# Modulated transformer layer with two gated FFNs, retention and windowed attention

A Trainium2 kernel in Tile, and a series of changes to it. Each change is traced through the code, then its result is given.

The kernel runs one layer over 256 tokens: modulation vectors from `w_ada`, a first gated FFN, retention beside windowed attention, a second FFN and a final norm. The first 16 gate and up chunks of FFN1 are built in four groups of `k` columns (2, 4, 6 and 4), so that matmuls start before all modulation columns exist; `visit` adds one group to a chunk's two PSUM banks and `to_parts` moves finished sums to SBUF. The two `stay` chunks of each group but the last keep their banks and open the next group, which walks the chunks in reverse. Weights are split into a high F32R part and a remainder, and `products` adds three matmul terms. SP issues its loads in code order, and outside the `ORDERED` blocks and the `issue_after` edges Tile orders the rest by data dependencies and by the slots of each tag.

## The inputs

The reference program's inputs, by name, type and shape:

~~~text
x: float32 [1, 256, 2048]
c: float32 [1, 2048]
w_ada: float32 [1, 2048, 18432]
b_ada: float32 [1, 18432]
norm_ffn1: float32 [1, 2048]
w_ffn1_gu: float32 [1, 2048, 11264]
w_ffn1_down: float32 [1, 5632, 2048]
norm_mix: float32 [1, 2048]
w_in: float32 [1, 2048, 13312]
w_ret_branch: float32 [1, 2048, 2048]
w_swa_branch: float32 [1, 2048, 2048]
w_out: float32 [1, 2048, 2048]
sinks: float32 [1, 32]
norm_ffn2: float32 [1, 2048]
w_ffn2_gu: float32 [1, 2048, 11264]
w_ffn2_down: float32 [1, 5632, 2048]
norm_final: float32 [2048]
~~~

## The kernel

This version passes the check below. Parts that the changes do not touch are left out, as marked.

~~~python
from contextlib import ExitStack
import numpy as np
import concourse.bass as bass
import concourse.tile as tile
from concourse import mybir
from concourse._compat import with_exitstack
F32 = mybir.dt.float32
F32R = mybir.dt.float32r
U16 = mybir.dt.uint16
AF = mybir.ActivationFunctionType
ALU = mybir.AluOpType
AX = mybir.AxisListType
PSUM = bass.MemoryType.PSUM
P = 128
S = 256
D = 2048
DFF = 5632
NT = S // P
KD = D // P
KF = DFF // P
CH = 512
KB = 4
EPS = 1e-6
RAWS = 4
EARLY = 8
RH, RDK, RDV = 8, 128, 256
QH, KVH, HD = 32, 8, 64
O_RQ, O_RK, O_RV, O_RG = 0, 1024, 2048, 4096
O_SQ, O_SK, O_SV, O_GR, O_GS = 6144, 8192, 8704, 9216, 11264
C_ID = 0
C_COS = C_ID + P
C_SIN = C_COS + NT * 64
C_MASK = C_SIN + NT * 64
C_DEC = C_MASK + 3 * P
C_END = C_DEC + RH * 2 * P
def constants():
    f = np.float32
    half = RDK // 2
    inv = f(1.0) / (f(10000.0) ** (np.arange(half, dtype=f) / f(half)))
    ang = (np.arange(S, dtype=f)[:, None] * inv[None, :]).astype(f)
    cos = np.cos(ang.astype(np.float64)).astype(f).reshape(NT, P, half)
    sin = np.sin(ang.astype(np.float64)).astype(f).reshape(NT, P, half)
    i = np.arange(P)
    causal = np.where(i[None, :] <= i[:, None], 0.0, -1e30).astype(f)
    before = np.where(i[None, :] > i[:, None], 0.0, -1e30).astype(f)
    lg = np.log(1.0 - 2.0 ** (-5.0 - np.arange(RH, dtype=np.float64)))
    dq = i[None, :] - i[:, None]
    dec = np.zeros((P, RH, 2, P))
    for h in range(RH):
        dec[:, h, 0] = np.where(dq >= 0, np.exp(lg[h] * np.maximum(dq, 0)), 0.0)
        dec[:, h, 1] = np.exp(lg[h] * (dq + P))
    dec *= RDK**-0.5
    return np.ascontiguousarray(
        np.concatenate(
            [
                np.eye(P),
                cos.transpose(1, 0, 2).reshape(P, -1),
                sin.transpose(1, 0, 2).reshape(P, -1),
                causal,
                before,
                causal,
                dec.reshape(P, -1),
            ],
            axis=1,
        ).astype(f)
    )
@with_exitstack
def layer_kernel(
    ctx: ExitStack,
    tc: tile.TileContext,
    x,
# ... lines 72 to 79 left out
    w_ret_branch,
    w_swa_branch,
    w_out,
    sinks,
    norm_ffn2,
    w_ffn2_gu,
    w_ffn2_down,
    norm_final,
    consts,
    x_t,
    out,
):
    nc = tc.nc
    ctx.enter_context(tc.manual_schedule(engines={mybir.EngineType.SP}))
    b_ada = b_ada[0]
    one = ctx.enter_context(tc.tile_pool(name="one", bufs=1))
    raws = ctx.enter_context(tc.tile_pool(name="raws", bufs=RAWS))
    wsp = ctx.enter_context(tc.tile_pool(name="wsp", bufs=3))
    asp = ctx.enter_context(tc.tile_pool(name="asp", bufs=2))
    slots = ctx.enter_context(tc.tile_pool(name="slots", bufs=4))
    tmp = ctx.enter_context(tc.tile_pool(name="tmp", bufs=5))
    flat = ctx.enter_context(tc.tile_pool(name="flat", bufs=3))
    back = ctx.enter_context(tc.tile_pool(name="back", bufs=4))
    two = ctx.enter_context(tc.tile_pool(name="two", bufs=2))
    psa = ctx.enter_context(tc.tile_pool(name="psa", bufs=4, space=PSUM))
    psm = ctx.enter_context(tc.tile_pool(name="psm", bufs=2, space=PSUM))
    psd = ctx.enter_context(tc.tile_pool(name="psd", bufs=2, space=PSUM))
    HALF = -0.5
    uid = [0]
    def nm(s):
        uid[0] += 1
        return f"{s}_{uid[0]}"
    def acc_bank():
        return psa.tile([P, CH], F32, tag="acc", name=nm("pa"))
    def bank():
        return psm.tile([P, CH], F32, tag="ps", name=nm("ps"))
    def side_bank():
        return psd.tile([P, CH], F32, tag="pd", name=nm("pd"))
    def t512():
        return tmp.tile([P, CH], F32, tag="t512", name=nm("t"))
    def a512():
        return t512()
    def slot():
        return slots.tile([P, KD * S], F32, tag="slot", name=nm("slot"))
    def small(n, tag):
        return two.tile([P, n], F32, tag=tag, name=nm(tag))
    small_c = one.tile([P, C_DEC], F32, tag="small_c", name="small_c")
    ident = small_c[:, C_ID : C_ID + P]
    c_row = one.tile([P, D], F32, tag="row", name="c_row")[0:1, :]
    nc.sync.dma_start(c_row, c)
    b_rows = b_ada.rearrange("(k p) -> k p", p=P)
    rows = t512()
    def small_loads():
        nc.scalar.dma_start(ident, consts[:, C_ID : C_ID + P])
        nc.scalar.dma_start(rows[:, P : 2 * P], b_rows[:P])
        nc.scalar.dma_start(rows[:KD, :P], norm_ffn1[0].rearrange("(k p) -> k p", p=P))
        for i, src in enumerate((norm_mix, norm_ffn2)):
            nc.gpsimd.dma_start(
                rows[i * KD : (i + 1) * KD, 3 * P :], src[0].rearrange("(k p) -> k p", p=P)
            )
        nc.gpsimd.dma_start(rows[: 9 * KD - P, 2 * P : 3 * P], b_rows[P:])
    x_sb = one.tile([P, NT, D], F32, tag="x", name="x_sb")
    eps = one.tile([P, 1], F32, tag="eps", name="eps")
    nc.vector.memset(eps, EPS)
    ones = t512()[0:1, :P]
    nc.vector.memset(ones, 1.0)
    sink_b = one.tile([P, QH], F32, tag="sink", name="sink_b")
    cact = one.tile([P, D], F32, tag="cact", name="cact")
    def spread(j):
        pt = acc_bank()
        nc.tensor.matmul(pt, ones, c_row[:, j * CH : (j + 1) * CH], start=True, stop=True)
        nc.scalar.activation(cact[:, j * CH : (j + 1) * CH], pt, AF.Silu)
    gains = one.tile([P, 3, KD], F32, tag="gains", name="gains")
    bcols = one.tile([P, 9, KD], F32, tag="bcols", name="bcols")
    all_b = bcols.rearrange("p m k -> p (m k)")
    def columns_first():
        pt = bank()
        nc.tensor.transpose(pt[:, :KD], rows[:KD, :P], ident[:KD, :KD])
        nc.tensor.transpose(pt[:, P : 2 * P], rows[:, P : 2 * P], ident)
        nc.scalar.mul(gains[:, 0, :], pt[:, :KD], HALF)
        nc.scalar.copy(all_b[:, :P], pt[:, P : 2 * P])
    def columns_rest():
        pt = bank()
        n, at = 2 * KD, 9 * KD - P
        with tc.issue_after(newest[-1]):
            nc.tensor.transpose(pt[:, :n], rows[:n, 3 * P :], ident[:n, :n])
            nc.tensor.transpose(
                pt[:, P : P + at], rows[:at, 2 * P : 3 * P], ident[:at, :at]
            )
        nc.vector.tensor_copy(gains[:, 1:, :].rearrange("p g k -> p (g k)"), pt[:, :n])
        nc.vector.tensor_copy(all_b[:, P:], pt[:, P : P + at])
        for m in (4, 7):
            nc.vector.tensor_scalar_add(bcols[:, m, :], bcols[:, m, :], 1.0)
    modc = one.tile([P, 9, KD], F32, tag="modc", name="modc")
    AQ = 4
    def ada_load(m, k, w, loads=1):
        src = w_ada[(m * KD + k) * P : (m * KD + k + 1) * P, :]
        for i in range(loads):
            at = slice(i * D // loads, (i + 1) * D // loads)
            nc.sync.dma_start(w[:, at], src[:, at])
    def ada_pass(k, w, sums, q, passes=AQ):
        at = slice(q * D // passes, (q + 1) * D // passes)
        nc.vector.tensor_tensor_reduce(
# ... lines 183 to 186 left out
            scalar=0.0,
            op0=ALU.mult,
            op1=ALU.add,
            accum_out=sums[:, k, q : q + 1],
        )
    def ada_sums():
        return two.tile([P, KD, AQ], F32, tag="sums", name=nm("sums"))
    def ada_end(m, ks, sums, i=None, passes=AQ):
        dest = modc[:, m, ks]
        if passes > 1:
            nc.vector.tensor_reduce(
                out=dest, in_=sums[:, ks, :passes], axis=AX.X, op=ALU.add
            )
            nc.vector.tensor_add(dest, dest, bcols[:, m, ks])
        else:
            nc.vector.tensor_add(dest, sums[:, ks, 0], bcols[:, m, ks])
        if i is not None:
            nc.vector.tensor_mul(dest, dest, gains[:, i, ks])
    def raw_row():
        raw = raws.tile([P, KB, CH], F32, tag="raw", name=nm("raw"))
        return raw.rearrange("p k n -> p (k n)")
    def two_rows(both=None):
        both = slot() if both is None else both
        turn = [both[:, :D], both[:, D:]]
        def place():
            turn.append(turn.pop(0))
            return turn[-1]
        return place
    def conditioning(outputs, place, behind):
        tiles = [(m, k) for m, _, _ in outputs for k in range(KD)]
        held = {}
        step = 0
        for m, gain, row in outputs:
            sums = ada_sums()
            for k in range(KD):
                for q in range(AQ):
                    for i in range(step // AQ, min((step + pace["ahead"]) // AQ + 1, len(tiles))):
                        if i not in held:
                            held[i] = place()
                            ada_load(*tiles[i], held[i])
                    if behind is not None and step < 2 * AQ:
                        with tc.issue_after(behind.ins):
                            ada_pass(k, held[step // AQ], sums, q)
                    else:
                        ada_pass(k, held[step // AQ], sums, q)
                    step += 1
                    if k == KD - 1 and q == AQ - 1:
                        ada_end(m, slice(0, KD), sums, gain)
                        if row is not None:
                            gate_out(m, row)
                    yield
    def gate_out(m, row):
        ps = bank()
        nc.tensor.transpose(ps[:KD, :P], modc[:, m, :], ident)
        flat = t512()[:KD, :P]
        nc.scalar.mul(flat, ps[:KD, :P], row)
        nc.gpsimd.dma_start(gate_d[m // 3].rearrange("(k p) -> k p", p=P), flat)
    def gate_row():
        return one.tile([P, D], F32, tag="row", name=nm("row"))
    gate_d = [tc.dram_tile([D], F32, name=f"gate_d{i}") for i in range(3)]
    def gate_load(row, m):
        return nc.gpsimd.dma_start(row, gate_d[m // 3][None, :].broadcast_to([P, D]))
    pace = {"steps": iter(()), "rate": 0.0, "due": 0.0, "behind": None}
    def set_pace(outputs, halves, place, ahead):
        assert next(pace["steps"], None) is None
        pace["steps"] = conditioning(outputs, place, pace["behind"])
        pace["rate"] = len(outputs) * KD * AQ / halves
        pace["due"] = 0.0
        pace["ahead"] = ahead
    def tick():
        pace["due"] += pace["rate"]
        while pace["due"] >= 1.0:
            pace["due"] -= 1.0
            next(pace["steps"], None)
    turns = []
    def turn_step():
        for one_turn in list(turns):
            if next(one_turn, turns) is turns:
                turns.remove(one_turn)
    def soon(one_turn):
        next(one_turn)
        turns.append(one_turn)
    side = []
    def step():
        while side:
            try:
                next(side[0])
                break
            except StopIteration:
                side.pop(0)
    def load(w, kb, c0):
        raw = raws.tile([P, KB, CH], F32, tag="raw", name=nm("raw"))
        nc.sync.dma_start(raw, w[c0 // CH, :, kb * KB : (kb + 1) * KB, :])
        return raw
    def products(banks, ah, al, wh, wl, starts, ends, halves=range(NT)):
        n = ah.shape[1]
        parts = ((ah, wh), (al, wh), (ah, wl))
        for i, (act, weights) in enumerate(parts):
            for j in range(n):
                for t in halves:
                    product = nc.tensor.matmul(
                        banks[t],
                        act[:, j, t * P : (t + 1) * P],
                        weights[:, j, :],
                        start=starts and i == 0 and j == 0,
                        stop=ends and i == 2 and j == n - 1,
                    )
        newest.append(product.ins)
        del newest[:-1]
    def split(pool, tag, src, n, hi_engine="act"):
        k = src.shape[1]
        hi = pool.tile([P, 2, n], F32R, tag=tag + "h", name=nm(tag + "h"))[:, :k, :]
        lo = pool.tile([P, 2, n], F32R, tag=tag + "l", name=nm(tag + "l"))[:, :k, :]
        cast.append(nc.scalar.copy(hi, src).ins)
        del cast[:-1]
        low.append(nc.vector.tensor_sub(lo, src, hi.bitcast(F32)).ins)
        del low[:-1]
        return hi, lo
    cast, low, newest = [], [], []
    def pair_tile():
        return asp.tile([P, 2, CH], F32, tag="a", name=nm("a"))
    class Held:
        def __init__(self):
            self.hi = one.tile([P, KD, S], F32R, tag="hh", name=nm("hh"))
            self.lo = one.tile([P, KD, S], F32R, tag="hl", name=nm("hl"))
        def pair(self, k2):
            return self.hi[:, 2 * k2 : 2 * k2 + 2, :], self.lo[:, 2 * k2 : 2 * k2 + 2, :]
    class Whole:
        def __init__(self, tiles):
            self.tiles = tiles
        def pair(self, k2, home=None):
# ... lines 318 to 320 left out
            if home is None:
                both = pair_tile()
                home = [both[:, i].bitcast(F32R) for i in range(2)]
            hi, lo = (one_half.rearrange("p (k s) -> p k s", k=2) for one_half in home)
            nc.scalar.copy(hi, v)
            nc.vector.tensor_sub(lo, v, hi.bitcast(F32))
            return hi, lo
    class Kept(Whole):
        def __init__(self, tiles, home):
            super().__init__(tiles)
            self.home = home.rearrange("p i (h n) -> p (i h) n", h=2)
            self.made = {}
        def pair(self, k2, home=None):
            if k2 < 4:
                return super().pair(k2, home)
            if k2 not in self.made:
                both = self.home[:, k2 - 4, :].rearrange("p (i n) -> p i n", i=2)
                self.made[k2] = super().pair(k2, [both[:, i] for i in range(2)])
            return self.made[k2]
    def gemm_part(act, w, col0s, banks, kb, KT, ahead=None, close=None):
        pairs = [act.pair(kb * 2 + h) for h in range(2)]
        for i, c0 in enumerate(col0s):
            raw = None if ahead else load(w, kb, c0)
            for h in range(2):
                if ahead:
                    wh, wl = ahead[h]
                else:
                    wh, wl = split(wsp, "w", raw[:, 2 * h : 2 * h + 2, :], CH)
                ah, al = pairs[h]
                ends = kb * KB + 2 * h + 2 == KT or (i == close and h == 1)
                products(banks[i], ah, al, wh, wl, kb + h == 0, ends)
                tick()
            turn_step()
    def gemm(act, w, col0s, KT=KD, ahead=None):
        banks = [[acc_bank() for _ in range(NT)] for _ in col0s]
        for kb in range(KT // KB):
            gemm_part(act, w, col0s, banks, kb, KT, None if kb else ahead)
            step()
        return banks
    def home_tile():
        return slots.tile([P, 2, KD * P], F32R, tag="slot", name=nm("home"))
    def views_of(home):
        return [home[:, i].rearrange("p (k n) -> p k n", n=CH) for i in range(2)]
    def home_views():
        return views_of(home_tile())
    def at_first_use(make):
        made = []
        def get():
            if not made:
                made.append(make())
            return made[0]
        return get
# ... lines 373 to 383 left out
    def weight_by_parts(w, kb, c0, home=None):
        raw = load(w, kb, c0)
        made = {}
        def high(h):
            if home is None:
                made[h] = [
                    wsp.tile([P, 2, CH], F32R, tag=tag, name=nm(tag)) for tag in ("wh", "wl")
# ... lines 391 to 395 left out
        def low(h):
            hi, lo = made[h]
            pace["behind"] = nc.vector.tensor_sub(
                lo, raw[:, 2 * h : 2 * h + 2, :], hi.bitcast(F32)
            )
        return high, low, made
    def transpose_to(dest, src_of, n, ps=None):
        ps = ps or bank()
        for j in range(n):
            nc.tensor.transpose(ps[:, j * P : (j + 1) * P], src_of(j), ident)
        nc.any.tensor_copy(dest, ps[:, : n * P])
    def words(t):
        return t.bitcast(U16).rearrange("p (n i) -> p n i", i=2)
    def turn_by_dma(dest, src, pool=flat, tag="flat"):
        held = {}
        def apart():
            planes = pool.tile([P, CH], F32, tag=tag, name=nm("flat"))
            planes = planes.bitcast(U16).rearrange("p (i n) -> p i n", i=2)
            with tc.issue_after(cast[-1]):
                for i in range(2):
                    nc.scalar.copy(planes[:, i, :], words(src)[:, :, i])
            held["planes"] = planes
        def turn():
            turned = back.tile([P, 2, KB, P], U16, tag="back", name=nm("back"))
            nc.sync.dma_start_transpose(
                turned.rearrange("p i k n -> p (i k) n"),
                held["planes"].rearrange("p i n -> p (i n)"),
            )
            held["turned"] = turned
        into = dest.bitcast(U16).rearrange("p k (s i) -> p k s i", i=2)
        def together():
            with tc.issue_after(cast[-1]):
                for i in range(2):
                    nc.scalar.copy(into[:, :, :, i], held["turned"][:, i])
# ... lines 430 to 442 left out
    def flat_tile():
        return flat.tile([P, CH], F32, tag="flat", name=nm("flat"))
    def square_sum(dest, src, unread=side_bank):
        nc.scalar.activation(unread(), src, AF.Square, accum_out=dest)
    def root_table():
        nc.scalar.activation(small(1, "root"), eps, AF.Abs_reciprocal_sqrt)
# ... lines 449 to 457 left out
    class Root:
        def __init__(self, ssq, t):
            self.base = mean_of_three(ssq, t)
            self.last = ssq[:, t * 4 + 3 : t * 4 + 4]
            self.r, self.v, self.q = (small(1, tag) for tag in ("rs1", "var", "rq1"))
        def root(self):
            nc.scalar.activation(
                self.r, self.last, AF.Abs_reciprocal_sqrt, bias=self.base, scale=1.0 / D
            )
        def mean(self):
            nc.vector.tensor_scalar(
                out=self.v, in0=self.last, scalar1=1.0 / D, scalar2=self.base,
                op0=ALU.mult, op1=ALU.add,
            )
        def near(self):
            nc.vector.scalar_tensor_tensor(
                out=self.q, in0=self.v, scalar=self.r, in1=self.r, op0=ALU.mult, op1=ALU.mult
            )
        def nearer(self):
            nc.vector.scalar_tensor_tensor(
                out=self.r, in0=self.q, scalar=-3.0, in1=self.r, op0=ALU.add, op1=ALU.mult
            )
        def all(self):
            for piece in (self.root, self.mean, self.near, self.nearer):
                piece()
            return self.r
    def modulated(h, k, src, m_shift):
        nc.scalar.activation(
            h, src, AF.Identity,
            bias=modc[:, m_shift, k : k + 1], scale=modc[:, m_shift + 1, k : k + 1],
        )
    def parts_of_h(held, k, h):
        h = h.rearrange("p (k s) -> p k s", s=S)
        nc.scalar.copy(held.hi[:, k : k + 2, :], h)
        nc.vector.tensor_sub(held.lo[:, k : k + 2, :], h, held.hi[:, k : k + 2, :].bitcast(F32))
    def add_gated(bank, t, c0, gate, ssq):
        y = t512()
        xs = x_sb[:, t, c0 : c0 + CH]
# ... lines 496 to 500 left out
        square_sum(ssq[:, t * 4 + ci : t * 4 + ci + 1], xs)
    def later(work, then=None, quick=False):
        (a0, t0, m0), (a1, t1, m1) = work
        order = [a0, a1, None, None, None, t0, t1, None, m0]
# ... lines 505 to 531 left out
    def later_at_once(work):
        for which, steps in enumerate((4, 1, 0)):
            for parts in work:
                parts[which]()
            for _ in range(steps):
                yield
    def swiglu_up(banks_g, banks_u, tiles, ci, parts=None, by_dma=False):
        k0 = ci * KB
        dest = tiles[k0 // KD].rearrange("p (k s) -> p k s", s=S)
# ... lines 541 to 561 left out
    def ffn_up(held, w, tiles, first, bg=None, turned=(), ahead=None):
        for ci in range(first, DFF // CH):
            bg = bg or gemm(held, w, [ci * CH])[0]
            bu = gemm(held, w, [DFF + ci * CH], ahead=ahead)[0]
            swiglu_up(bg, bu, tiles, ci, by_dma=ci in turned)
            bg = ahead = None
    ORDERED = {mybir.EngineType.PE, mybir.EngineType.DVE, mybir.EngineType.Activation}
    def spare_of(held):
        return [
            t[:, KD // 2 :, :].rearrange("p (k a) s -> p k (a s)", a=2)
            for t in (held.hi, held.lo)
        ]
    def down_product(act, w, gate, KT, spare, before, after, parted=False):
# ... lines 575 to 588 left out
        with tc.manual_schedule(engines=ORDERED):
# ... lines 590 to 594 left out
            def place(kb, h):
# ... lines 596 to 602 left out
                return [back.tile([P, CH], F32R, tag="back", name=nm("back")) for _ in range(2)]
# ... lines 604 to 656 left out
            def gated(t):
                y[t] = t512()
                nc.vector.tensor_mul(y[t], banks[1][t], gate[:, c0 : c0 + CH])
            def added(t):
                xs = x_sb[:, t, c0 : c0 + CH]
                nc.vector.tensor_add(xs, xs, y[t])
            def squared(t):
                square_sum(
                    ssq[:, t * 4 + 3 : t * 4 + 4], x_sb[:, t, c0 : c0 + CH], flat_tile
                )
# ... lines 667 to 671 left out
    ORDER = """
# ... lines 673 to 680 left out
    ON_ACT = (2, 3, 3, 3, 2, 3, 3, 3)
# ... lines 682 to 686 left out
        def before():
            wt = weight(w, 0, c0, home_views())
            for h in range(2):
                parts[0, h] = wt(h)
# ... lines 691 to 697 left out
            def norm(t, kb):
                xn[t, kb] = flat_tile()
                xs = x_sb[:, t, kb * CH : (kb + 1) * CH]
                nc.vector.tensor_scalar(
                    out=xn[t, kb], in0=xs, scalar1=roots[t].r, scalar2=HALF,
                    op0=ALU.mult, op1=ALU.mult,
                )
            def turn(t, kb):
                ps[t, kb] = bank(), side_bank()
                for j in range(KB):
                    js = slice(j * P, (j + 1) * P)
                    to = ps[t, kb][j >= ON_ACT[t * 4 + kb]]
                    nc.tensor.transpose(to[:, js], xn[t, kb][:, js], ident)
# ... lines 711 to 730 left out
            def of_held(t, kb):
                ks, ts = slice(kb * KB, (kb + 1) * KB), slice(t * P, (t + 1) * P)
                h4 = hs[t, kb].rearrange("p (k s) -> p k s", s=P)
                return h4, held.hi[:, ks, ts], held.lo[:, ks, ts]
            def high(t, kb):
                h4, hi, _ = of_held(t, kb)
                nc.scalar.copy(hi, h4)
            def low(t, kb):
                h4, hi, lo = of_held(t, kb)
                nc.vector.tensor_sub(lo, h4, hi.bitcast(F32))
            def head(t, kb, h):
                if not banks:
                    banks.extend(acc_bank() for _ in range(NT))
                k2 = kb * 2 + h
                products(
                    banks, *held.pair(k2), *parts[kb, h], k2 == 0, 2 * k2 + 2 == KD, [t]
                )
# ... lines 748 to 772 left out
    behind = [[back.tile([P, CH], F32, tag="back", name=nm("back")) for _ in range(NT)] for _ in range(2)]
    def part_of(n):
        if n < 2:
            return behind[n]
        if n >= 14:
            return [beside[n - 14][:, t, :] for t in range(NT)]
        at = ((n - 2) % 4) * NT * CH
        return [part[(n - 2) // 4][:, at + t * CH : at + (t + 1) * CH] for t in range(NT)]
    early = [ada_sums() for _ in range(2)]
    rows_of = {}
    def place(m, k):
        if k < 1:
            rows_of[m, k] = raw_row()
        else:
            ring.append(ring.pop(0))
            rows_of[m, k] = ring[-1]
        ada_load(m, k, rows_of[m, k], 2 if k < 2 else 1)
    firsts = (2 * EARLY - 1, 2 * EARLY - 2)
    def first_tile(i, k):
        n = firsts[i]
        c0 = (n % 2) * DFF + (n // 2) * CH
        at = 2 * i + k
        nc.sync.dma_start(first_raw[:, at, :], gu[c0 // CH, :, k, :])
    for t in range(NT):
        nc.sync.dma_start(x_sb[:, t, :], x[0, t * P : (t + 1) * P, :])
    small_loads()
    place(1, 0)
    place(0, 0)
    first_raw = raws.tile([P, KB, CH], F32, tag="raw", name=nm("raw"))
# ... lines 802 to 809 left out
    def square(t, ci, on_act):
        dest = ssq[:, t * 4 + ci : t * 4 + ci + 1]
        xs = x_sb[:, t, ci * CH : (ci + 1) * CH]
        if on_act:
            square_sum(dest, xs, flat_tile)
            return
        nc.vector.tensor_tensor_reduce(
            out=flat_tile(), in0=xs, in1=xs, scale=1.0, scalar=0.0,
            op0=ALU.mult, op1=ALU.add, accum_out=dest,
        )
    def turned_x(k0):
        xn = [t512()[:, : 2 * P] for _ in range(NT)]
        for t in range(NT):
            nc.scalar.mul(xn[t], x_sb[:, t, k0 * P : (k0 + 2) * P], r[:, t : t + 1])
        turned = [bank()[:, :S] for _ in range(2)]
        for i in range(2):
            for t in range(NT):
                nc.tensor.transpose(
                    turned[i][:, t * P : (t + 1) * P], xn[t][:, i * P : (i + 1) * P], ident
                )
        return turned
    TURNED = 6
    root_row = []
    def roots_in_rows():
        root_row.append(one.tile([P, D], F32, tag="row", name="root_row")[:, :S])
        diag = t512()
        for t in range(NT):
            nc.scalar.mul(diag[:, t * P : (t + 1) * P], ident, r[:, t : t + 1])
        full = flat_tile()[:, :P]
        nc.gpsimd.memset(full, 1.0)
        rows_ps = bank()
        with tc.issue_after(newest[-1]):
            nc.tensor.matmul(rows_ps[:, :S], full, diag[:, :S], start=True, stop=True)
        nc.scalar.copy(root_row[0], rows_ps[:, :S])
    def normed_columns(k0):
        xt = t512()
        both = xt.rearrange("p (k s) -> p k s", s=S)
        nc.sync.dma_start(both, x_t[k0 : k0 + 2].rearrange("k p s -> p k s"))
        nc.gpsimd.tensor_tensor(
            out=both, in0=both, in1=root_row[0][:, None, :].broadcast_to([P, 2, S]), op=ALU.mult
        )
        return [xt[:, i * S : (i + 1) * S] for i in range(2)]
    def group(ks, passes=2):
        for k0 in ks[::2]:
            srcs = normed_columns(k0) if k0 >= TURNED else None
            for k in (k0, k0 + 1):
                for m in (1, 0):
                    if (m, k) not in rows_of:
                        place(m, k)
                    for q in range(passes):
                        ada_pass(k, rows_of[m, k], early[m], q, passes)
                    yield
            for m in (1, 0):
                ada_end(m, slice(k0, k0 + 2), early[m], 0 if m else None, passes)
            h = t512()
            for i, src in enumerate(srcs or turned_x(k0)):
                modulated(h[:, i * S : (i + 1) * S], k0 + i, src, 0)
            parts_of_h(held, k0, h)
    banks, moved = {}, set()
    for n, one_bank in zip(firsts, (acc_bank, side_bank)):
        banks[n] = [one_bank() for _ in range(NT)]
    def end_of(m, k):
        dest = modc[:, m, k : k + 1]
        nc.vector.scalar_tensor_tensor(
            out=dest, in0=early[m][:, k, 0:1], scalar=early[m][:, k, 1:2],
            in1=bcols[:, m, k : k + 1], op0=ALU.add, op1=ALU.add,
        )
        if m:
            nc.vector.tensor_mul(dest, dest, gains[:, 0, k : k + 1])
    def whole_products(k, h):
        for i, n in enumerate(firsts):
            for t in range(NT):
                nc.tensor.matmul(
                    banks[n][t], h[:, k * S + t * P : k * S + (t + 1) * P],
                    first_raw[:, 2 * i + k, :], start=k == 0, stop=k == 1,
                )
    with tc.manual_schedule(engines=ORDERED):
        spread(0)
        spread(1)
        square(0, 0, True)
        spread(2)
        for ci in (1, 2, 3):
            square(0, ci, False)
        square(1, 0, True)
        spread(3)
        square(1, 1, True)
        columns_first()
        for ci in (2, 3):
            square(1, ci, False)
        root_table()
        ada_pass(0, rows_of[1, 0], early[1], 0, 2)
        v, q = small(NT, "rvar"), small(NT, "rq2")
        nc.vector.tensor_reduce(
            out=v, in_=ssq.rearrange("p (t c) -> p t c", t=NT), axis=AX.X, op=ALU.add
        )
        nc.vector.tensor_scalar(
            out=v, in0=v, scalar1=1.0 / D, scalar2=EPS, op0=ALU.mult, op1=ALU.add
        )
        nc.scalar.activation(r, v, AF.Abs_reciprocal_sqrt)
# ... lines 909 to 911 left out
        nc.vector.scalar_tensor_tensor(
            out=r, in0=q, scalar=-3.0, in1=r, op0=ALU.add, op1=ALU.mult
        )
        nc.vector.tensor_scalar_add(bcols[:, 1, :], bcols[:, 1, :], 1.0)
        first_x = turned_x(0)
        ada_pass(0, rows_of[0, 0], early[0], 0, 2)
        end_of(1, 0)
        ada_pass(0, rows_of[0, 0], early[0], 1, 2)
        end_of(0, 0)
        h = t512()
        modulated(h[:, :S], 0, first_x[0], 0)
        whole_products(0, h)
# ... lines 924 to 929 left out
        whole_products(1, h)
    bounds = (0, 2, 6, 12, 16)
    groups = [range(a, b) for a, b in zip(bounds, bounds[1:])]
    chunks = list(range(2 * EARLY))
    def load_blocks(n, ks):
        raw = raws.tile([P, KB, CH], F32, tag="raw", name=nm("raw"))
        c0 = (n % 2) * DFF + (n // 2) * CH
        nc.sync.dma_start(raw[:, : len(ks), :], gu[c0 // CH, :, ks[0] : ks[-1] + 1, :])
        return raw
    def visit(n, ks, ends, ticks=False):
        starts = n not in banks
        if starts:
            banks[n] = [acc_bank() for _ in range(NT)]
        raw_of = [(load_blocks(n, part), part) for part in (ks[:KB], ks[KB:]) if part]
        pieces = [
            (raw[:, a : a + 2, :], part[a : a + 2])
            for raw, part in raw_of
            for a in range(0, len(part), 2)
        ]
        for raw, part in pieces:
            a, b = part[0] - ks[0], part[-1] + 1 - ks[0]
            hl = slice(part[0], part[-1] + 1)
            wh, wl = split(wsp, "w", raw[:, : len(part), :], CH)
            products(
                banks[n],
                held.hi[:, hl, :],
                held.lo[:, hl, :],
                wh,
                wl,
                starts and a == 0,
                b == len(ks) and ends,
            )
            if ticks:
                tick()
    def to_parts(n):
        for p, b in zip(part_of(n), banks.pop(n)):
            if n in moved:
                nc.vector.tensor_add(p, p, b)
            else:
                with tc.issue_after(cast[-1]):
                    nc.scalar.copy(p, b)
        moved.add(n)
    ROWS_FFN1 = [(2, None, 0.5), (4, 1, None), (3, None, None)]
    row_ring = []
    def place_row():
        return row_ring[0]() if row_ring else raw_row()
    for g, ks in enumerate(groups):
        final = g == len(groups) - 1
        if final:
            set_pace(ROWS_FFN1, 32 * 192 // 32, place_row, 1)
        order = chunks if (len(groups) - g) % 2 else chunks[::-1]
        coming = iter(()) if final else group(groups[g + 1], 1 if g == 0 else 2)
        due = 0 if final else 2 * len(groups[g + 1])
        stay = () if final else order[-2:]
        for i, n in enumerate(order):
            if g == 0 and n in firsts:
                continue
            visit(n, ks, n not in stay, final)
            if final:
                turn_step()
            last = len(order) - 2
            if g == 0:
                by = [min(due, -(-j * due // 12)) for j in (i - 2, i - 1)]
                by = by[1] - by[0]
            else:
                by = (i + 1) * due // last - i * due // last if i < last else i == last
            for _ in range(by + (g == 0 and i == last)):
                next(coming, None)
            if g == 0:
                for m in {2: firsts[:1], 3: (order[2], firsts[1])}.get(i, order[i - 1 : i]):
                    if m not in stay:
                        to_parts(m)
                if i == 3:
                    columns_rest()
                if i == 5:
                    roots_in_rows()
            if n in stay or g == 0:
                continue
            if not final:
                to_parts(n)
            elif n % 2:
                swiglu_up(
                    banks.pop(n - 1),
                    banks.pop(n),
                    tiles,
                    n // 2,
                    (part_of(n - 1), part_of(n)),
                    n // 2 % 2 == 1,
                )
    gate = gate_row()
    tiles.append(slot())
    row_ring.append(two_rows())
    pace["rate"] = (192 - 32) / 117
    pace["ahead"] = AQ
    ffn_up(held, gu, tiles, EARLY, turned=range(EARLY, DFF // CH))
    gate_in = gate_load(gate, 2)
    wi = w_in[0]
# ... lines 1027 to 1029 left out
    for t in range(NT):
        nc.gpsimd.dma_start(x_d[t], x_sb[:, t, :])
    soft = one.tile([P, NT * D], F32, tag="x", name="soft")
    planes_of = one.tile([P, D], F32, tag="row", name="planes_of")
    RATE_SOFT, RATE_AFTER = 0.25, 0.95
    row_ring.clear()
    set_pace([(7, 2, None), (6, None, None), (5, None, 1.0)], 192 / 0.95, place_row, 2)
    def rows_beside():
        for _ in range(7):
            yield
        row_ring.append(two_rows(one.tile([P, 2 * D], F32, tag="x", name="rows_x")))
        pace["ahead"] = AQ
    def in_chunk(c0):
        return gemm(held, wi, [c0])[0]
    with tc.issue_after(gate_in.ins):
        nc.gpsimd.dma_start(small_c[:, C_COS:], consts[:, C_COS:C_DEC])
        nc.gpsimd.dma_start(sink_b, sinks.broadcast_to([P, QH]))
    kvs = slot()
    skt = kvs[:, : KVH * S].rearrange("p (h s) -> p h s", h=KVH)
# ... lines 1049 to 1051 left out
    for t in range(NT):
        for g in range(2):
            kd = t512()
            nc.vector.tensor_copy(
                kd.rearrange("p (h a d) -> p h a d", h=4, a=2),
                b[t][:, g * 256 : (g + 1) * 256]
                .rearrange("p (h d) -> p h d", h=4)[:, :, None, :]
                .broadcast_to([P, 4, 2, HD]),
            )
            work.append(
                turn_by_dma(skt[:, g * 4 : g * 4 + 4, t * P : (t + 1) * P], kd)
            )
    turns.append(later_by_three(work))
    b = gemm(held, wi, [O_SV], ahead=ahead)[0]
    for t in range(NT):
        nc.any.tensor_copy(sv[:, t, :], b[t])
    qo = slot().rearrange("p (k s) -> p k s", s=S)
    mask = small_c[:, C_MASK : C_MASK + 3 * P]
    QUADS, HQ = QH // 4, 4
    W3 = 3 * P
# ... lines 1072 to 1129 left out
    def quad_apart():
        with tc.issue_after(cast[-1]):
            for a in range(2):
                src = logits[:, 2 * a : 2 * a + 2, :].rearrange("p h n -> p (h n)")
                for i in range(2):
                    nc.scalar.copy(planes[:, a, i, :], words(src)[:, :, i])
# ... lines 1136 to 1146 left out
    def quad_together(turned):
        for a in range(2):
            into = turned_p[:, 2 * a : 2 * a + 2].rearrange("p h b q -> p (h b q)")
            with tc.issue_after(low[-1]):
                for i in range(2):
                    nc.vector.tensor_copy(
                        words(into)[:, :, i], turned[a][:, i * 2 * W3 : (i + 1) * 2 * W3]
                    )
# ... lines 1155 to 1169 left out
    def softmax_heads():
        turned = {}
        for at in range(4 * (QUADS + 1) + 2):
# ... lines 1173 to 1181 left out
            if part == 3 and g >= 1:
                quad_together(turned.pop(g - 1))
                if g == QUADS:
                    dec.append(one.tile([P, D], F32, tag="row", name="dec"))
# ... lines 1186 to 1196 left out
        def asking(ci=ci):
            asked.add(ci)
            if ci == 0:
                pace["rate"] = RATE_SOFT
                side.append(softmax_heads())
# ... lines 1202 to 1282 left out
    def gates(p):
        sg = slot().rearrange("p (g i t n) -> p g i t n", g=2, i=2, t=NT)
        for g, off in ((0, O_GR), (1, O_GS)):
            for i in range(2):
                b = in_chunk(off + (2 * p + i) * CH)
                for t in range(NT):
                    nc.scalar.activation(sg[:, g, i, t, :], b[t], AF.Sigmoid)
        return sg
# ... lines 1291 to 1329 left out
    x_sb = one.tile([P, NT, D], F32, tag="x", name="x_sb")
# ... lines 1331 to 1340 left out
    gf = one.tile([P, KD * S], F32, tag="hh", name="gf")[:, :D]
    spare = one.tile([P, 2, KD * P], F32R, tag="hl", name="spare")
    nc.gpsimd.dma_start(gf, norm_final[None, :].broadcast_to([P, D]))
    gate_load(gate, 8)
    def final(roots, adding, tail):
        whole, half_done = adding
        for t in range(NT):
# ... lines 1348 to 1365 left out
            else:
# ... lines 1367 to 1369 left out
                nc.vector.scalar_tensor_tensor(
                    out=base, in0=first, scalar=1.0 / D, in1=base, op0=ALU.mult, op1=ALU.add
                )
                half_done(1)
                scaled(3, slice(CH // 2, CH))
            r = roots[t].all()
            for ci in range(4):
                if ci != 1:
                    nc.vector.tensor_scalar(
                        out=o[ci], in0=o[ci], scalar1=r, scalar2=HALF,
                        op0=ALU.mult, op1=ALU.mult,
                    )
                else:
                    nc.scalar.mul(o[ci], o[ci], r)
                queue = nc.scalar if ci % 2 else nc.sync
                queue.dma_start(out[0, t * P : (t + 1) * P, ci * CH : (ci + 1) * CH], o[ci])
    down_product(
        Whole(tiles), w_ffn2_down[0], gate, KF, views_of(spare), lambda: None, final, True
    )
_INS = [
# ... lines 1390 to 1407 left out
_BY_CHUNK = [
# ... lines 1409 to 1417 left out
_OUTS = [((1, S, D), "float32")]
def kernel(**inputs):
    import numpy as _np
    import concourse.bacc as _bacc
    import concourse.tile as _tile
    from concourse import mybir as _mybir
    from concourse.bass_utils import run_bass_kernel_spmd as _run
    nc = _bacc.Bacc("TRN2", target_bir_lowering=False, num_devices=1, dynamic_dma_scratch_size=2048)
    arrays, args = {}, []
    given = {n: inputs[n] for n in _INS}
    given["consts"] = constants()
    given["w_ada"] = _np.asarray(given["w_ada"])[0].T
    given["x_t"] = _np.asarray(given["x"])[0].T.reshape(KD, P, S)
    for name in _BY_CHUNK:
        w = _np.asarray(given[name])
        given[name] = w.reshape(1, w.shape[1] // P, P, w.shape[2] // CH, CH).transpose(
            0, 3, 2, 1, 4
        )
    for name, v in given.items():
        a = _np.ascontiguousarray(v)
        arrays[f"in_{name}_dram"] = a
        args.append(
            nc.dram_tensor(
# ... lines 1441 to 1443 left out
    for i, (shape, dtype) in enumerate(_OUTS):
        dt = _mybir.dt.from_np(_np.dtype(dtype))
        args.append(nc.dram_tensor(f"out_{i}_dram", shape, dt, kind="ExternalOutput").ap())
    with _tile.TileContext(nc, schedule_with_timeline_sim=True) as tc:
        layer_kernel(tc, *args)
    r = _run(nc, [arrays], core_ids=[0])
    got = tuple(r.results[0][f"out_{i}_dram"] for i in range(len(_OUTS)))
    return got[0]
~~~

## The check

Each version is built for the chip and then run in the instruction-level simulator with its race detector on. The run must end, and the outputs must be finite and agree with the reference within bounds. A version can fail by a data race (a PSUM bank conflict among them), a semaphore race, a deadlock, NaN or inf, wrong values, a read of memory that it has not written, or a refusal by the build. The simulator fills memory that was never written with NaN and refuses most reads of bytes that still belong to an earlier tile. Tile gives a tile its slot at its first write; tiles of one tag take their slots in the order in which the code first writes them, while other ready work may be reordered; a deadlock over slots is found when the kernel is built.

## Change 1, to the kernel above

This one passes the check and is taken as given; a later change starts from it.

~~~diff
--- before.py
+++ after.py
@@ -1,4 +1,4 @@
-from contextlib import ExitStack
+from contextlib import ExitStack, nullcontext
 import numpy as np
 import concourse.bass as bass
 import concourse.tile as tile
@@ -86,7 +86,6 @@
     w_ffn2_down,
     norm_final,
     consts,
-    x_t,
     out,
 ):
     nc = tc.nc
@@ -212,6 +211,9 @@
             turn.append(turn.pop(0))
             return turn[-1]
         return place
+    own_sums = [
+        small_c[:, C_COS : C_COS + KD * AQ].rearrange("p (k q) -> p k q", q=AQ)
+    ]
     def conditioning(outputs, place, behind):
         tiles = [(m, k) for m, _, _ in outputs for k in range(KD)]
         held = {}
@@ -828,30 +830,8 @@
                     turned[i][:, t * P : (t + 1) * P], xn[t][:, i * P : (i + 1) * P], ident
                 )
         return turned
-    TURNED = 6
-    root_row = []
-    def roots_in_rows():
-        root_row.append(one.tile([P, D], F32, tag="row", name="root_row")[:, :S])
-        diag = t512()
-        for t in range(NT):
-            nc.scalar.mul(diag[:, t * P : (t + 1) * P], ident, r[:, t : t + 1])
-        full = flat_tile()[:, :P]
-        nc.gpsimd.memset(full, 1.0)
-        rows_ps = bank()
-        with tc.issue_after(newest[-1]):
-            nc.tensor.matmul(rows_ps[:, :S], full, diag[:, :S], start=True, stop=True)
-        nc.scalar.copy(root_row[0], rows_ps[:, :S])
-    def normed_columns(k0):
-        xt = t512()
-        both = xt.rearrange("p (k s) -> p k s", s=S)
-        nc.sync.dma_start(both, x_t[k0 : k0 + 2].rearrange("k p s -> p k s"))
-        nc.gpsimd.tensor_tensor(
-            out=both, in0=both, in1=root_row[0][:, None, :].broadcast_to([P, 2, S]), op=ALU.mult
-        )
-        return [xt[:, i * S : (i + 1) * S] for i in range(2)]
     def group(ks, passes=2):
         for k0 in ks[::2]:
-            srcs = normed_columns(k0) if k0 >= TURNED else None
             for k in (k0, k0 + 1):
                 for m in (1, 0):
                     if (m, k) not in rows_of:
@@ -862,7 +842,7 @@
             for m in (1, 0):
                 ada_end(m, slice(k0, k0 + 2), early[m], 0 if m else None, passes)
             h = t512()
-            for i, src in enumerate(srcs or turned_x(k0)):
+            for i, src in enumerate(turned_x(k0)):
                 modulated(h[:, i * S : (i + 1) * S], k0 + i, src, 0)
             parts_of_h(held, k0, h)
     banks, moved = {}, set()
@@ -1001,8 +981,6 @@
                         to_parts(m)
                 if i == 3:
                     columns_rest()
-                if i == 5:
-                    roots_in_rows()
             if n in stay or g == 0:
                 continue
             if not final:
@@ -1427,7 +1405,6 @@
     given = {n: inputs[n] for n in _INS}
     given["consts"] = constants()
     given["w_ada"] = _np.asarray(given["w_ada"])[0].T
-    given["x_t"] = _np.asarray(given["x"])[0].T.reshape(KD, P, S)
     for name in _BY_CHUNK:
         w = _np.asarray(given[name])
         given[name] = w.reshape(1, w.shape[1] // P, P, w.shape[2] // CH, CH).transpose(
~~~

## Change 2, on top of change 1

This one passes the check and is taken as given; a later change starts from it.

~~~diff
--- before.py
+++ after.py
@@ -1,4 +1,4 @@
-from contextlib import ExitStack, nullcontext
+from contextlib import ExitStack
 import numpy as np
 import concourse.bass as bass
 import concourse.tile as tile
@@ -211,9 +211,6 @@
             turn.append(turn.pop(0))
             return turn[-1]
         return place
-    own_sums = [
-        small_c[:, C_COS : C_COS + KD * AQ].rearrange("p (k q) -> p k q", q=AQ)
-    ]
     def conditioning(outputs, place, behind):
         tiles = [(m, k) for m, _, _ in outputs for k in range(KD)]
         held = {}
@@ -845,7 +842,7 @@
             for i, src in enumerate(turned_x(k0)):
                 modulated(h[:, i * S : (i + 1) * S], k0 + i, src, 0)
             parts_of_h(held, k0, h)
-    banks, moved = {}, set()
+    banks, moved, unlinted = {}, set(), set()
     for n, one_bank in zip(firsts, (acc_bank, side_bank)):
         banks[n] = [one_bank() for _ in range(NT)]
     def end_of(m, k):
~~~

## Change 3, to the kernel above

~~~diff
--- before.py
+++ after.py
@@ -278,7 +278,7 @@
         raw = raws.tile([P, KB, CH], F32, tag="raw", name=nm("raw"))
         nc.sync.dma_start(raw, w[c0 // CH, :, kb * KB : (kb + 1) * KB, :])
         return raw
-    def products(banks, ah, al, wh, wl, starts, ends, halves=range(NT)):
+    def products(banks, ah, al, wh, wl, starts, ends, halves=range(NT), seeded=False):
         n = ah.shape[1]
         parts = ((ah, wh), (al, wh), (ah, wl))
         for i, (act, weights) in enumerate(parts):
@@ -290,6 +290,7 @@
                         weights[:, j, :],
                         start=starts and i == 0 and j == 0,
                         stop=ends and i == 2 and j == n - 1,
+                        skip_group_check=seeded,
                     )
         newest.append(product.ins)
         del newest[:-1]
@@ -865,7 +866,7 @@
             for i, src in enumerate(srcs or turned_x(k0)):
                 modulated(h[:, i * S : (i + 1) * S], k0 + i, src, 0)
             parts_of_h(held, k0, h)
-    banks, moved = {}, set()
+    banks, moved, unlinted = {}, set(), set()
     for n, one_bank in zip(firsts, (acc_bank, side_bank)):
         banks[n] = [one_bank() for _ in range(NT)]
     def end_of(m, k):
@@ -936,10 +937,18 @@
         c0 = (n % 2) * DFF + (n // 2) * CH
         nc.sync.dma_start(raw[:, : len(ks), :], gu[c0 // CH, :, ks[0] : ks[-1] + 1, :])
         return raw
-    def visit(n, ks, ends, ticks=False):
+    def visit(n, ks, ends, ticks=False, ends_all=False):
         starts = n not in banks
+        seeded = starts and n in moved and not ends_all
         if starts:
             banks[n] = [acc_bank() for _ in range(NT)]
+        if starts:
+            unlinted.discard(n)
+        if seeded:
+            unlinted.add(n)
+            for b, p in zip(banks[n], part_of(n)):
+                with tc.issue_after(cast[-1]):
+                    nc.scalar.copy(b, p)
         raw_of = [(load_blocks(n, part), part) for part in (ks[:KB], ks[KB:]) if part]
         pieces = [
             (raw[:, a : a + 2, :], part[a : a + 2])
@@ -956,8 +965,9 @@
                 held.lo[:, hl, :],
                 wh,
                 wl,
-                starts and a == 0,
+                starts and a == 0 and not seeded,
                 b == len(ks) and ends,
+                seeded=n in unlinted,
             )
             if ticks:
                 tick()
@@ -1426,8 +1436,8 @@
     arrays, args = {}, []
     given = {n: inputs[n] for n in _INS}
     given["consts"] = constants()
+    given["x_t"] = _np.asarray(given["x"])[0].T.reshape(KD, P, S)
     given["w_ada"] = _np.asarray(given["w_ada"])[0].T
-    given["x_t"] = _np.asarray(given["x"])[0].T.reshape(KD, P, S)
     for name in _BY_CHUNK:
         w = _np.asarray(given[name])
         given[name] = w.reshape(1, w.shape[1] // P, P, w.shape[2] // CH, CH).transpose(
~~~

The change makes `visit` copy `part_of(n)` into new `banks[n]` and start those products without the `start` flag, while `to_parts` and `swiglu_up` stay as they were. Two things are to be checked: whether the written-bits of each seeded `acc_bank` are set wherever the matmuls must add, and whether each partial sum enters the total exactly once through the seed, `to_parts` and `swiglu_up`.

Group 0 ends with chunks 1 and 0 in `banks`, two `acc_bank` tiles each, which is all four `psa` slots. Their first matmuls carried `start` and covered 128 partitions by 512 columns, so every written-bit in those banks is set. The Trainium skill's PSUM page states that ScalarE writes leave the bits alone and that a matmul without the flag adds where they are set. The seed is therefore added to, and this place holds.

Call a chunk's group sums S0 to S3. Chunk 2 enters group 1 with S0 in `part_of(2)` and 2 in `moved`. The seed puts S0 in the bank and the matmuls make it S0 + S1. `to_parts(2)` then runs `nc.vector.tensor_add(p, p, b)`, which leaves 2·S0 + S1. Group 2 seeds from that and adds again: 4·S0 + 2·S1 + S2.

Chunks 2 to 13 all go this way. Chunks 14 and 15, seeded in group 1 and kept through `stay`, reach 2·S0 + S1 + S2. The gate and up sums are wrong before `swiglu_up` sees them.

Verdict: it gives wrong values.

Result: the version gave wrong values.

~~~text
output 0 (1, 256, 2048): relative error 1.212e+00 (under 2e-2 is asked for); farthest at (0, 145, 1291): -6.4667768478393555 for 91.31541442871094
~~~

## Change 4, on top of change 2

~~~diff
--- before.py
+++ after.py
@@ -277,7 +277,7 @@
         raw = raws.tile([P, KB, CH], F32, tag="raw", name=nm("raw"))
         nc.sync.dma_start(raw, w[c0 // CH, :, kb * KB : (kb + 1) * KB, :])
         return raw
-    def products(banks, ah, al, wh, wl, starts, ends, halves=range(NT)):
+    def products(banks, ah, al, wh, wl, starts, ends, halves=range(NT), seeded=False):
         n = ah.shape[1]
         parts = ((ah, wh), (al, wh), (ah, wl))
         for i, (act, weights) in enumerate(parts):
@@ -289,6 +289,7 @@
                         weights[:, j, :],
                         start=starts and i == 0 and j == 0,
                         stop=ends and i == 2 and j == n - 1,
+                        skip_group_check=seeded,
                     )
         newest.append(product.ins)
         del newest[:-1]
@@ -913,10 +914,18 @@
         c0 = (n % 2) * DFF + (n // 2) * CH
         nc.sync.dma_start(raw[:, : len(ks), :], gu[c0 // CH, :, ks[0] : ks[-1] + 1, :])
         return raw
-    def visit(n, ks, ends, ticks=False):
+    def visit(n, ks, ends, ticks=False, ends_all=False):
         starts = n not in banks
+        seeded = starts and n in moved and not ends_all
         if starts:
             banks[n] = [acc_bank() for _ in range(NT)]
+        if starts:
+            unlinted.discard(n)
+        if seeded:
+            unlinted.add(n)
+            for b, p in zip(banks[n], part_of(n)):
+                with tc.issue_after(cast[-1]):
+                    nc.scalar.copy(b, p)
         raw_of = [(load_blocks(n, part), part) for part in (ks[:KB], ks[KB:]) if part]
         pieces = [
             (raw[:, a : a + 2, :], part[a : a + 2])
@@ -940,11 +949,8 @@
                 tick()
     def to_parts(n):
         for p, b in zip(part_of(n), banks.pop(n)):
-            if n in moved:
-                nc.vector.tensor_add(p, p, b)
-            else:
-                with tc.issue_after(cast[-1]):
-                    nc.scalar.copy(p, b)
+            with tc.issue_after(cast[-1]):
+                nc.scalar.copy(p, b)
         moved.add(n)
     ROWS_FFN1 = [(2, None, 0.5), (4, 1, None), (3, None, None)]
     row_ring = []
@@ -961,7 +967,7 @@
         for i, n in enumerate(order):
             if g == 0 and n in firsts:
                 continue
-            visit(n, ks, n not in stay, final)
+            visit(n, ks, n not in stay, final, final or (g == len(groups) - 2 and n in stay))
             if final:
                 turn_step()
             last = len(order) - 2
~~~

The change copies `part_of(n)` into new `banks[n]` for seeded visits, turns `to_parts` into a plain copy, and adds a `seeded` parameter to `products`, whose call in `visit` is unchanged. Two things are to be checked: whether the first matmul of a seeded visit adds to the copied value in `banks[n]`, and whether the `stay` chunks' sums count exactly once up to `swiglu_up`.

`seeded` is `starts and n in moved and not ends_all`, so `starts` is true in every seeded visit. The call still passes `starts and a == 0`, and `products` turns that into `start` on its matmul with `i == 0` and `j == 0`, once for each of the two banks. That matmul writes 128 partitions by 512 columns. The Trainium skill's PSUM page states that a first matmul clears the bank's bits and overwrites. All of what `nc.scalar.copy(b, p)` put there is lost; the new parameter feeds only `skip_group_check`.

Call a chunk's group sums S0 to S3. For chunks 2 to 13 the bank holds S1 alone in group 1, and the plain copy in `to_parts` replaces S0 by it. Group 2 replaces that by S2. `swiglu_up` is handed S2 and S3, without columns 0 to 5 of 16.

Of the `stay` chunks, 14 and 15 lose S0 and hand on S1 + S2. Only chunks 0 and 1 are whole: S0 + S1 in the parts, S2 + S3 in the banks. Fourteen chunks lack terms, so the output is wrong.

Verdict: it gives wrong values.

Result: the version gave wrong values.

~~~text
output 0 (1, 256, 2048): relative error 8.742e-01 (under 2e-2 is asked for); farthest at (0, 235, 1291): 19.364303588867188 for -61.47105026245117
~~~

## Change 5, to the kernel above

~~~diff
--- before.py
+++ after.py
@@ -862,7 +862,7 @@
             for m in (1, 0):
                 ada_end(m, slice(k0, k0 + 2), early[m], 0 if m else None, passes)
             h = t512()
-            for i, src in enumerate(srcs or turned_x(k0)):
+            for i, src in enumerate(turned_x(k0)):
                 modulated(h[:, i * S : (i + 1) * S], k0 + i, src, 0)
             parts_of_h(held, k0, h)
     banks, moved = {}, set()
~~~

The change makes `group` take its columns from `turned_x(k0)` for every pair, while `normed_columns` is still called and its result `srcs` is no longer read. Two things are to be checked: whether `turned_x` yields for `k0 >= TURNED` the values and layout that `srcs` gave `modulated`, and whether the `t512` and `bank()` slots keep turning over with `xt` still written.

`turned_x` multiplies `x_sb[:, t, k0 * P : (k0 + 2) * P]` by `r[:, t : t + 1]` and transposes into `turned[i]`: 128 channels of column `k0 + i` by 256 tokens. `srcs` held the same: `x_t` is `x` transposed into `(KD, P, S)`, and `root_row` is a matrix of ones times the diagonal of `r`, that is `r` along the tokens. Values and shape agree. `modulated` now reads a bank, and ScalarE can read PSUM.

A pair with `k0 >= TURNED` takes four `t512` tiles of five: `xt`, two `xn` and `h`. `xt` is filled by an SP load and last touched by the GpSimd multiply that follows it in the code; nothing in `turned_x` is needed to free it. The transposes free `xn`, `modulated` frees both banks and `parts_of_h` frees `h`, with no `yield` from `turned_x` on.

The next pair's `xt` load, ordered on SP, waits only for such earlier work, whose `w_ada` rows SP was given before it. No circle forms, and the unread `xt` costs time only.

Verdict: it passes the check.

Result: the version passed the check.
